# A change to a kernel

A Trainium2 kernel in raw Bass. Each change is traced through the code before it is run; then its result is given, and at the end why.

## The inputs

From the reference program:

~~~python
D_MODEL = 1024
BATCH = 1
SEQ = 256
DEPTH = 2
N_A = DEPTH // 2
N_B = DEPTH - N_A
CHUNK = 64
LEFT_CHUNKS = 8
BAND = (LEFT_CHUNKS + 1) * CHUNK
PAD = LEFT_CHUNKS * CHUNK
D_RNN = D_MODEL
LRU_BLOCKS = 8
LRU_BW = D_RNN // LRU_BLOCKS
CONV_W = 4
LRU_C = 8.0
N_HEADS = 16
HEAD_DIM = D_MODEL // N_HEADS
MAX_REL = 2 * CHUNK
MIN_REL = -(CHUNK - 1)
NREL = MAX_REL - MIN_REL + 1
D_FF = 4 * D_MODEL
EPS = 1e-6
DEPTH_2 = 1
MOBA_HEADS = 8
MOBA_HEAD_DIM = 64
MOBA_BLOCK = 256
MOBA_TOPK = 3
MOBA_QCHUNK = 64
SWA_Q_HEADS = 8
SWA_KV_HEADS = 2
SWA_HEAD_DIM = 64
SWA_WINDOW = 128
SWA_BLOCK = 128
MEM_HEADS = 4
MEM_HEAD_DIM = 128
MEM_LEN = 256
NUM_BUCKETS = 32
MAX_EXACT = NUM_BUCKETS // 2
REL_MAX_DISTANCE = 128
N_SELF_HEADS = MOBA_HEADS + SWA_Q_HEADS
FFN_HIDDEN = 2816
CONV_WIDTH = 3
RMS_EPS = 1e-6
MOBA_W = MOBA_HEADS * MOBA_HEAD_DIM
SWA_QW = SWA_Q_HEADS * SWA_HEAD_DIM
SWA_KVW = SWA_KV_HEADS * SWA_HEAD_DIM
MEM_W = MEM_HEADS * MEM_HEAD_DIM
_drawn_inputs = setup_inputs
def setup_inputs(seed=0):
    out = dict(first_inputs(seed))
    for name, value in second_inputs(seed + 1).items():
        if name != "x":
            out[name + "_2"] = value
    return out
def setup_inputs(seed=0):
    import zlib
    import numpy as np
    out = dict(_drawn_inputs(seed))
    spreads = {}
    factors = {'a_b_gate': 8.0,
     'kv_norm': 3.765,
     'k_norm': 8.0,
     'b_norm': 8.0,
     'b_q_norm': 8.0,
     'b_rel_bias': 6.947,
     'norm_ffn_post_2': 7.733,
     'norm_mem_2': 8.0,
     'swa_sinks_2': 33.808,
     'ffn_conv_b_2': 4.705,
     'norm_mix_post_2': 4.293,
     'rel_bias_2': 8.0,
     'w_branch_moba_2': 3.237,
     'w_branch_swa_2': 3.695}
    for name, (base, spread) in spreads.items():
        noise = np.random.default_rng([zlib.crc32(name.encode()), seed]).standard_normal(out[name].shape)
        drawn = base * np.exp(spread * noise) if base else spread * noise
        out[name] = __import__('jax').numpy.asarray(drawn.astype(out[name].dtype))
    for name, factor in factors.items():
        out[name] = (out[name] * factor).astype(out[name].dtype)
    return out
~~~

## The kernel

This version passes the check below. Parts that the changes do not touch are left out, as marked.

~~~python
from contextlib import ExitStack
import numpy as np
import concourse.bass as bass
from concourse import mybir
F32 = mybir.dt.float32
F32R = mybir.dt.float32r
ALU = mybir.AluOpType
ACT = mybir.ActivationFunctionType
AX_X = mybir.AxisListType.X
P = 128
T = 256
TT = T // P
# ... lines 13 to 18 left out
NREL = 192
MASKED = -1.0e30
LRU_C = 8.0
SLOTS = 4
LEAD = 3
UNIT = 2048
U_REC, U_GATE, U_LRU = [0, 1, 3, 5], [2, 4, 6, 8], 7
U_MEMK, U_MEMV, U_ROUT = 9, 11, 13
U_MLP0 = 17
U_K, U_Q, U_V, U_O = 49, 53, 57, 61
# ... lines 29 to 38 left out
G_REC, G_GATE, G_MEMK = [0, 2, 6, 10], [4, 8, 12, 14], 16
# ... lines 40 to 44 left out
def steps_of_units():
    n = []
    for u in range(N_UNITS):
        if u == U_LRU:
# ... lines 49 to 57 left out
            n.append(4 if any(v <= u < v + 2 for v in U_BR) else 2)
        elif u >= U_FFN:
            v = u - U_FFN
            n.append(2 if v < 2 or (v < N_UNITS - U_FFN - 1 and (v - 2) % 3 < 2) else 1)
        else:
            n.append(1)
# ... lines 64 to 73 stand in the diff
SQ_POST = [6, 8]
ROOTS = [2 * i for i in range(9)]
KO = [0, 4, 1, 5, 2, 6, 3, 7]
def bank_of(g):
    if g in [f + i for f in (G_REC[0], G_MLP0, G_MLP1, G_QMB, G_FFN) for i in range(2)]:
# ... lines 79 to 89 left out
def bass_blocks(nc, A, out):
# ... lines 91 to 95 left out
    a_in = A["a_w_in"][0]
    w_in2 = A["w_in_2"][0]
    w_kv = A["w_kv"]
    w_mem = A["w_mem_kv_2"][0]
# ... lines 100 to 102 left out
    w_units += [A["a_w_gate"][0].rearrange("k p n -> p k n"), gate_[3]]
    w_units += [cols(w_mem, KT, 256 * i) for i in range(2)]
    w_units += [rows(w_mem, 512 * i, 4, 512, 512) for i in range(2)]
    w_units += [rows(A["a_w_out"][0], 256 * i) for i in range(4)]
    def mlp_units(layer):
        up = [cols(A["w_up"][layer], KT, 256 * i) for i in range(16)]
        down = [rows(A["w_down"][layer], 256 * i) for i in range(16)]
# ... lines 110 to 115 left out
    w_units += [rows(A["b_w_q"][0], 256 * i) for i in range(4)]
    w_units += [rows(w_kv, 256 * i, 2, D, D) for i in range(4)]
    w_units += [rows(A["b_w_o"][0], 256 * i) for i in range(4)]
# ... lines 119 to 125 left out
    branch = lambda name: [rows(A[name][0], 0, 4, 512 * i, 512) for i in range(2)]
    w_units += gates2(0) + gates2(1) + branch("w_branch_moba_2") + gates2(2)
    w_units += branch("w_branch_swa_2") + branch("w_branch_mem_2")
    w_units += [rows(A["w_out_2"][0], 256 * i) for i in range(4)]
    up2, down2 = A["w_ffn_up_2"][0], A["w_ffn_down_2"][0]
# ... lines 131 to 137 left out
    with ctx:
        def sb(name, shape, dt=F32):
            return ctx.enter_context(nc.sbuf_tensor(name, shape, dt))
        def sem(name):
            return ctx.enter_context(nc.semaphore(name))
        bias_rows = nc.dram_tensor("bias_rows", [32, 384], F32, kind="Internal").ap()
        raw = sb("raw", [P, SLOTS, UNIT])
        whi = sb("whi", [P, SLOTS, UNIT], F32R)
        wlo = sb("wlo", [P, SLOTS, UNIT], F32R)
        res = sb("res", [P, TT, D])
        XA = sb("XA", [P, KT, 2, T], F32R)
# ... lines 149 to 156 left out
        sinks = sb("sinks", [P, 8])
# ... lines 158 to 170 left out
        PS = ctx.enter_context(nc.psum_tensor("PS", [P, 8, 512], F32))
        def area(o, n):
            return arena[:, o:o + n]
        S = [2048 * i for i in range(5)]
# ... lines 175 to 179 left out
        gate = area(S[2], 2048).rearrange("p (k n) -> p k n", k=8)
# ... lines 181 to 208 left out
        erow = area(S[2], 768).rearrange("p (k n) -> p k n", k=2)
        onehot = area(S[3], 384)
        relb = area(S[3] + 512, 16)
        s_landed = [sem(f"landed{i}") for i in range(SLOTS)]
        s_hi = sem("split_hi")
        s_lo = sem("split_lo")
        s_step = sem("pe_steps")
        s_evac = sem("group_evac")
# ... lines 217 to 220 left out
        s_ms, s_rms = sem("meansq_kq"), sem("rootmeansq_kq")
        s_xn, s_xnT = sem("xn_ready"), sem("xn_transposed")
        s_xhi, s_xlo = sem("x_hi"), sem("x_lo")
        s_chain = sem("dve_chain")
        s_achain = sem("act_chain")
        s_pchain = sem("pool_chain")
        s_const = sem("constants")
        s_ident = sem("identity")
        s_small, s_tables = sem("small_loads"), sem("pool_loads")
        s_x = sem("x_loaded")
        s_mem = sem("mem_loaded")
        s_vT, s_vec = sem("vectors_transposed"), sem("vectors_ready")
        s_e1, s_eps, s_e2 = sem("rel_rows"), sem("rel_psum"), sem("rel_rows2")
        s_ew = sem("bias_rows_written")
        s_b1l, s_b1 = sem("bias1_loaded"), sem("bias1_masked")
        s_b2l, s_b2 = sem("bias2_loaded"), sem("bias2_masked")
        s_sp0, s_sp1, s_spz, s_cc = sem("softplus_in"), sem("softplus_in2"), sem("softplus_exp"), sem("decay_scale")
# ... lines 238 to 240 left out
        s_a, s_q, s_sq, s_scan, s_gelu, s_y, s_yh, s_yl = (
# ... lines 242 to 263 left out
        def mlp_base(layer):
            return (U_MLP0, G_MLP0, 0) if layer == 0 else (U_MLP1, G_MLP1, 16)
        def out_of(H):
            return H // 2 if H < 32 else 16 + (H - 32)
        def ends_out(H):
            return H >= 32 or H % 2 == 1
        def attn_dst(o):
            return (XB, o) if o < 8 else (XB, (o - 8) % 8)
        N_SMALL = (11, 11)
        ubr = area(S[2], 1024).rearrange("p (b n) -> p b n", b=4)
        def xnT(bank, k):
            b = bank + 2 * (k // 4)
            return PS[:, b:b + 2, P * (k % 4):P * (k % 4) + P]
        def place_of(H):
            if H < 32:
                return prob3[:, H % 3, :], probT3[:, H % 2, :], H % 3
            return prob_me[:, H % 2, :], probT_me[:, H % 2, :], H % 3
        def score_bank(H):
            return 2 + H % 2
        def pt_bank(H):
            return 0 if H < 16 else 4 + H % 2
# ... lines 285 to 290 stand in the diff
        small_loads = []
        def small(dst, src):
            small_loads.append(lambda queue, done=s_small: queue.dma_start(dst, src).then_inc(done, 16))
        def vec(name, row, n):
            src = A[name].rearrange("a n -> (a n)") if len(A[name].shape) == 2 else A[name]
            small(rows_in[row:row + n, 0, :], src.rearrange("(k n) -> k n", n=P))
# ... lines 297 to 304 left out
        small(rows_in[R_CW:R_CW + 32, 0, :], A["a_conv_w"][0].rearrange("w (k n) -> (w k) n", n=P))
        vec("a_lambda", R_LAM, 8)
        small(rows_in[R_BG:R_BG + 16, 0, :], A["a_b_gate"][0].rearrange("b (k n) -> (b k) n", n=P))
        fw = A["ffn_conv_w_2"][0].rearrange("w (k n) -> (w k) n", n=P)
        small(rows_in[0:88, 1, :], fw[0:88])
        small(rows_in[0:44, 2, :], fw[88:132])
        small(rows_in[44:88, 2, :], A["ffn_conv_b_2"][0].rearrange("(k n) -> k n", n=P))
        for r, name in enumerate(("k_norm", "b_q_norm")):
            src = A[name] if r == 0 else A[name][0]
            for half_ in range(2):
                small(rows_in[r:r + 1, 3, 64 * half_:64 * half_ + 64], src.rearrange("(a n) -> a n", a=1))
        @block.sync
        def _(sp):
            sp.dma_start(res[:], A["x"][0].rearrange("(t p) n -> p t n", p=P)).then_inc(s_x, 16)
            def load(u, slot, value):
                if value is not None:
                    sp.wait_ge(s_lo, value)
                dst = raw[:, slot, :].rearrange("p (k n) -> p k n", k=w_units[u].shape[1])
                if u in U_SWQ:
                    for h in range(2):
                        sp.dma_start(dst[:, :, P * h:P * h + P], w_units[u][:, :, h, :]).then_inc(s_landed[slot], 16)
                    return
                sp.dma_start(dst, w_units[u]).then_inc(s_landed[slot], 16)
            for u in range(N_UNITS):
                load(u, u % SLOTS, u - SLOTS + 1 if u >= SLOTS else None)
                if u == 0:
                    for load_small in small_loads[7:14]:
                        load_small(sp)
                if u == 3:
                    sp.wait_ge(s_xnT, 1)
                    sp.dma_start(xn, A["mem_2"][0].rearrange("(t p) n -> p t n", p=P)).then_inc(s_mem, 16)
            for t in range(TT):
                sp.wait_ge(s_add, 4 * A_FFN + 2 * t + 2)
                sp.dma_start(out[0, P * t:P * t + P, :], res[:, t, :]).then_inc(s_out, 16)
            sp.wait_ge(s_out, 16 * TT)
        @block.gpsimd
        def _(pool):
            pool.memset(ident[:], 0.0).then_inc(s_ident, 1)
            pool.wait_ge(s_ident, 1)
            pool.affine_select(out=ident[:], in_=ident[:], compare_op=ALU.not_equal, fill=1.0, base=0,
                               pattern=[[-1, P]], channel_multiplier=1).then_inc(s_ident, 1)
            pool.memset(mhalf[:], -0.5).then_inc(s_const, 1)
            for load_small in small_loads[:7]:
                load_small(pool, s_tables)
            for dst, src in ((erow[0:16, 0, 65:65 + NREL], A["b_rel_bias"][0]), (relb[0:32, :], A["rel_bias_2"]),
                             (onehot[0:32, :], A["bucket_onehot"]), (sinks[:], A["swa_sinks_2"][0].partition_broadcast(P))):
                pool.dma_start(dst, src).then_inc(s_tables, 16)
            pool.wait_ge(s_const, 1)
            chain = [0]
            def link(ins):
                chain[0] += 1
                ins.then_inc(s_pchain, 1)
                pool.wait_ge(s_pchain, chain[0])
            def roots(b):
                for t in range(TT):
                    pool.wait_ge(s_ss, 4 * b + 2 * t + 2)
                    link(pool.tensor_scalar(ss[:, 4 + t:5 + t], ss[:, 2 * t:2 * t + 1], ss[:, 2 * t + 1:2 * t + 2], EPS,
                                            ALU.add, ALU.add))
                    pool.tensor_tensor(rstd[:, t:t + 1], ss[:, 4 + t:5 + t], mhalf[:, 0:1], ALU.pow).then_inc(s_rstd, 1)
            def toeplitz(dst, row0, heads):
                src = bass.AP(bias_rows.tensor, row0 * 384 + 1, [[1, P], [384, heads], [1, T]])
                return pool.dma_start(dst, src)
            roots(SQ_NORM[0])
            pool.wait_ge(s_sp1, 1)
            link(pool.tensor_tensor(sp_a[:], sp_b[:], sp_b[:], ALU.mult))
            TERMS = 9
            link(pool.tensor_scalar(cneg[:], sp_a[:], 2.0 / (2 * TERMS + 1), 2.0 / (2 * TERMS - 1), ALU.mult, ALU.add))
            for n in range(TERMS - 2, -1, -1):
                link(pool.tensor_tensor(cneg[:], cneg[:], sp_a[:], ALU.mult))
                link(pool.tensor_scalar(cneg[:], cneg[:], 1.0, 2.0 / (2 * n + 1), ALU.mult, ALU.add))
            link(pool.tensor_tensor(cneg[:], cneg[:], sp_b[:], ALU.mult))
# ... lines 376 to 379 left out
            pool.dma_start(bias_rows[0:16, :], erow[0:16, 0, :]).then_inc(s_ew, 16)
            pool.wait_ge(s_e2, 1)
            pool.dma_start(bias_rows[16:32, :], erow[0:16, 1, :]).then_inc(s_ew, 16)
            for k in range(KT):
# ... lines 384 to 386 left out
                pool.tensor_tensor(XB[:, k, 1, :], xc[:, k, :], XB[:, k, 0, :].bitcast(F32), ALU.subtract)\
# ... lines 388 to 390 left out
                v = ig[:, 4 * h:4 * h + 4, :]
                pool.tensor_tensor(v, v, xc[:, 4 * h:4 * h + 4, :], ALU.mult).then_inc(s_ix, 1)
            pool.wait_ge(s_ew, 32)
            roots(SQ_NORM[2])
            toeplitz(bias1, 0, 16).then_inc(s_b1l, 16)
# ... lines 396 to 401 stand in the diff
            pool.wait_ge(s_b2l, 16)
            pool.affine_select(out=bias1[:, :, 0:P], in_=bias1[:, :, 0:P], compare_op=ALU.is_ge, fill=MASKED,
                               base=1 - P, pattern=[[0, 16], [1, P]], channel_multiplier=1).then_inc(s_b2, 1)
            pool.affine_select(out=bias1[:, 8:16, P:T], in_=bias1[:, 8:16, P:T], compare_op=ALU.is_ge, fill=MASKED,
                               base=P - 2, pattern=[[0, 8], [-1, P]], channel_multiplier=-1).then_inc(s_b2, 1)
            roots(SQ_NORM[5])
            for b in (1, 2):
                if b == 2:
                    pool.wait_ge(s_pv, 36)
                    for i, name in enumerate(("norm_mix_post_2", "norm_ffn_post_2")):
                        pool.dma_start(gpost[:, i, :], A[name][0].partition_broadcast(P)).then_inc(s_gp, 16)
                for k in range(8):
                    g = G_BR[b] + k
                    pool.wait_ge(s_evac, g + 1)
# ... lines 416 to 420 left out
        def _(act):
# ... lines 422 to 426 left out
            def split(u, it=0, units=0, steps=0):
                if u is None or u >= N_UNITS:
                    return
                s = u % SLOTS
                act.wait_ge(s_landed[s], it * (16 * units // SLOTS) + LANDED(u))
                if u >= SLOTS:
                    act.wait_ge(s_step, it * steps + AFTER[u - SLOTS])
                if u in U_SWQ:
                    act.activation(swq(whi, s, 0)[0], swq(raw, s, 0)[1], ACT.Copy)
                    act.activation(swq(whi, s, 1)[0], swq(raw, s, 1)[1], ACT.Copy).then_inc(s_hi, 1)
                    return
                act.activation(whi[:, s, :], raw[:, s, :], ACT.Copy).then_inc(s_hi, 1)
            def evac(g, step, dst, func=ACT.Copy, scale=1.0):
                act.wait_ge(s_step, step)
                act.activation(dst, PS[:, bank_of(g), 0:T], func, scale=scale).then_inc(s_evac, 1)
            def unit_a(u, g, dsts, func=ACT.Copy, scale=1.0):
                split(u + LEAD)
                for m, dst in enumerate(dsts):
                    evac(g + m, BEFORE(u) + m + 1, dst, func, scale)
            def unit_b(u):
                split(u + LEAD)
            def squares(b, src, ready):
                for i, (t, c, bank) in enumerate(pieces()):
                    ready(i)
                    v = PS[:, bank, :] if src is None else src[:, t, 512 * c:512 * c + 512]
                    junk = xn[:, t, 512 * c:512 * c + 512] if src is None else PS[:, bank, :]
# ... lines 453 to 457 left out
            def norm(n, src, outs, ready, bank=0):
                squares(SQ_NORM[n], src, ready)
                norm_hi(n, outs, bank)
            def norm_hi(n, outs, bank=0):
# ... lines 462 to 464 left out
                i = 0
                for X, row in outs:
                    for k in KO:
                        if i >= 2:
                            act.wait_ge(s_xlo, NORM_HI[n] + i - 1)
                        act.activation(X[:, k, 0, :].rearrange("p (t n) -> p t n", t=TT), xnT(bank, k), ACT.Copy,
                                       scale=vecs[:, row + k:row + k + 1]).then_inc(s_xhi, 1)
                        i += 1
            for load_small in small_loads[14:]:
                load_small(act)
            squares(SQ_NORM[0], res, lambda i: act.wait_ge(s_x, 16))
            split(0)
            norm_hi(0, [(XA, R_ANORM)])
            split(1)
            split(2)
            act.wait_ge(s_sp0, 1)
            act.activation(sp_b[:], sp_a[:], ACT.Exp, scale=-1.0).then_inc(s_spz, 1)
            def rec_unit(i):
                u, g = U_REC[i], G_REC[i]
                split(u + LEAD)
                for m, k in enumerate((2 * i, 2 * i + 1)):
                    act.wait_ge(s_step, BEFORE(u) + m + 1)
                    v = PS[:, bank_of(g + m), 0:T]
                    act.activation(xrec[:, k, 3:3 + T], v, ACT.Copy)
                    act.activation(xc[:, k, :], v, ACT.Identity, scale=vecs[:, R_CW + 24 + k:R_CW + 25 + k],
                                   bias=vecs[:, R_CB + k:R_CB + k + 1]).then_inc(s_evac, 1)
# ... lines 491 to 494 left out
            def gate_unit(i):
                unit_a(U_GATE[i], G_GATE[i], [gate[:, 2 * i + m, :] for m in range(2)], ACT.Gelu_apprx_tanh)
# ... lines 497 to 501 left out
            conv_hi(1)
            rec_unit(2)
            gate_unit(1)
            conv_hi(2)
            squares(SQ_NORM[1], xn, lambda i: act.wait_ge(s_mem, 16))
# ... lines 507 to 515 stand in the diff
                ins.then_inc(s_lru, 1)
            split(U_GATE[3] + LEAD)
            act.wait_ge(s_lru, 8)
            act.wait_ge(s_cc, 1)
            def decays(h):
                for n in range(4 * h, 4 * h + 4):
                    act.activation(av[:, n, :], rg[:, n, :], ACT.Exp, scale=cneg[:, n:n + 1]).then_inc(s_a, 1)
                for n in range(4 * h, 4 * h + 4):
                    act.activation(rg[:, n, :], rg[:, n, :], ACT.Tanh, scale=cpos[:, n:n + 1]).then_inc(s_a, 1)
            decays(0)
            norm_hi(1, [(XB, R_MEM)], bank=4)
            decays(1)
# ... lines 528 to 535 stand in the diff
            for k in range(2):
                act.wait_ge(s_y, k + 1)
                act.activation(XA[:, 4 * k:4 * k + 4, 0, :], xc[:, 4 * k:4 * k + 4, :], ACT.Copy).then_inc(s_yh, 1)
            unit_b(U_MEMV + 1)
            for i in range(4):
                unit_b(U_ROUT + i)
            def mlp(layer):
                u0, g0, _ = mlp_base(layer)
                st0 = BEFORE(u0)
                def hid(j, it=0):
                    act.wait_ge(s_evac, it * 4 + g0 + 2 * j + 2)
                    act.activation(XB[:, 2 * (j % 2):2 * (j % 2) + 2, 0, :], up[:, j % 2], ACT.Copy).then_inc(s_hh, 1)
                def relu(g, dst, step, it=0):
                    act.wait_ge(s_step, it * 6 + step)
                    act.activation(dst, PS[:, bank_of(g), 0:T], ACT.Relu).then_inc(s_relu, 1)
# ... lines 551 to 569 left out
            for i in range(4):
                unit_b(U_K + i)
# ... lines 572 to 583 left out
            unit_b(U_Q)
            kq_square(0)
            unit_b(U_Q + 1)
            kq_root(0)
            unit_b(U_Q + 2)
            kq_evac(0)
            unit_b(U_Q + 3)
            unit_b(U_V)
            kq_square(1)
            unit_b(U_V + 1)
            kq_root(1)
            unit_b(U_V + 2)
            kq_evac(1)
            unit_b(U_V + 3)
            def values_out():
                act.wait_ge(s_step, AFTER[U_V + 3])
# ... lines 600 to 603 left out
            def exps(H):
# ... lines 605 to 616 left out
                if 24 <= H < 32:
                    ins = act.activation(ssink[:, r, :], snmax[:, r, :], ACT.Exp, bias=sinks[:, H - 24:H - 23])
# ... lines 619 to 625 left out
            def attn_hi(H):
# ... lines 627 to 631 left out
                if o >= 8:
                    if (o - 8) % 4 == 0 and o >= 16:
                        act.wait_ge(s_step, AFTER[U_BR[0] + 1])
                act.activation(X[:, k, 0, :], PS[:, out_bank(H), 0:T], ACT.Copy).then_inc(s_ohi, 1)
            exps(0)
            exps(1)
            values_out()
# ... lines 639 to 649 stand in the diff
            mlp(1)
            norm(5, res, [(XA, R_MIX)], added(A_MLP1))
            two = lambda v, i: [v[:, 2 * i + m, :] for m in range(2)]
            for i in range(2):
                unit_a(U_QKV + i, G_QMB + 2 * i, two(qT_mb, i), scale=0.125)
            for i in range(2):
                unit_a(U_QKV + 2 + i, G_KMB + 2 * i, two(kT_mb, i))
            for i in range(2):
                unit_b(U_QKV + 4 + i)
            for i in range(2):
                unit_a(U_QKV + 6 + i, G_QSW + 2 * i, two(qT_sw, i), scale=0.125)
            unit_a(U_QKV + 8, G_KSW, [kT_sw])
            for i in range(2):
                unit_a(U_QKV + 9 + i, G_QME + 2 * i, two(qT_me, i), scale=float(P) ** -0.5)
            def gates(b, k, H, last):
# ... lines 665 to 668 left out
                evac(G_G2[b] + k, BEFORE(U_G2[b]) + k + 1, g_br[b][:, k, :], ACT.Tanh, 0.5)
# ... lines 670 to 683 left out
            act.wait_ge(s_evac, G_G2[2])
# ... lines 685 to 693 left out
            for i in range(4):
                unit_b(U_OUT2 + i)
            def product(i_product, u_last):
                return lambda i: act.wait_ge(*((s_tok, 3 * i_product + i + 1) if i < 3 else (s_step, AFTER[u_last])))
            squares(SQ_POST[0], None, product(A_OUT2, U_OUT2 + 3))
            norm(6, res, [(XA, R_FFN)], added(A_OUT2))
            def ffn_evac(u, g0, e, j):
                for m in range(2):
                    f, c = 2 * e + m, e * 22 + 2 * j + m
                    act.wait_ge(s_step, BEFORE(u) + m + 1)
                    v = PS[:, bank_of(g0 + m), 0:T]
                    act.activation(fu[:, f, 2:2 + T], v, ACT.Copy)
                    act.activation(fc[:, f, :], v, ACT.Identity, scale=fvec[:, 1, c:c + 1],
                                   bias=fvec[:, 1, 44 + c:45 + c]).then_inc(s_evac, 1)
            for j in range(FFN_STEPS):
# ... lines 709 to 715 left out
                act.activation(fc[:, 0:2, :], fc[:, 0:2, :], ACT.Gelu_apprx_tanh).then_inc(s_gelu2, 1)
# ... lines 717 to 723 left out
        def _(pe):
            def group(g, slot, m, view, ktiles, X, it=0, groups=0, k0=0, xready=None):
                if g >= ring_of(g):
                    pe.wait_ge(s_evac, it * groups + g - ring_of(g) + 1)
                hi, lo = view(whi, slot), view(wlo, slot)
                for i, k in enumerate(KO if ktiles == KT else range(ktiles)):
                    if xready is not None:
                        pe.wait_ge(s_xlo, xready + i + 1)
# ... lines 732 to 735 left out
                ins.then_inc(s_step, 1)
            def have(u, it=0, units=0):
                pe.wait_ge(s_lo, it * units + u + 1)
            def unit_a(u, g, X=XA, xready=None):
                have(u)
                for m in range(2):
                    group(g + m, u % SLOTS, m, W8, KT, X, xready=xready if m == 0 else None)
            def tokens(slot, view, ktiles, X, k0, bank, n, first, last, c0=0, width=512, pieces_=False):
                hi, lo = view(whi, slot), view(wlo, slot)
# ... lines 745 to 748 left out
                if last and pieces_:
# ... lines 750 to 756 left out
                    ins.then_inc(s_step, 1)
# ... lines 758 to 764 left out
                ins.then_inc(s_step, 1)
            def layer_b(u, X, bank=4, pieces_=True, ready=None):
                for i in range(4):
# ... lines 768 to 770 left out
                    tokens((u + i) % SLOTS, W2, 2, X, 2 * i, bank, 2, i == 0, i == 3, pieces_=pieces_)
            def norm_T(n, bank=0):
                for t in range(TT):
                    pe.wait_ge(s_xn, 2 * n + t + 1)
                    for k in range(KT):
                        ins = pe.transpose(PS[:, bank + t + 2 * (k // 4), P * (k % 4):P * (k % 4) + P],
                                           xn[:, t, P * k:P * k + P], ident[:])
                ins.then_inc(s_xnT, 1)
            pe.wait_ge(s_ident, 2)
            norm_T(0)
            pe.wait_ge(s_small, 16 * N_SMALL[0])
            pe.wait_ge(s_tables, 16 * N_SMALL[1])
            pe.transpose(PS[:, 6, 0:P], rows_in[:, 0, :], ident[:])
            for r in range(2):
                pe.transpose(PS[:, 6, P + 88 * r:P + 88 * r + 88], rows_in[0:88, 1 + r, :], ident[0:88, 0:88])
            pe.transpose(PS[:, 6, 384:386], rows_in[0:2, 3, :], ident[0:2, 0:2]).then_inc(s_vT, 1)
            pe.matmul(PS[0:16, 7, 0:384], relb[0:32, :], onehot[0:32, :], start=True, stop=True).then_inc(s_eps, 1)
            unit_a(U_REC[0], G_REC[0], xready=NORM_HI[0])
            unit_a(U_REC[1], G_REC[1])
            for i in range(2):
                unit_a(U_GATE[i], G_GATE[i])
                unit_a(U_REC[2 + i], G_REC[2 + i])
            unit_a(U_GATE[2], G_GATE[2])
            have(U_LRU)
# ... lines 795 to 800 stand in the diff
                    w, wl = W8(whi, s)[:, n, P * e:P * e + P], W8(wlo, s)[:, n, P * e:P * e + P]
                    dst = PS[:, 4 + n % 4, T * e:T * e + T]
                    pe.matmul(dst, w, XB[:, n, 0, :], start=(e == 0), stop=False, skip_group_check=True)
# ... lines 804 to 810 stand in the diff
                unit_a(U_MEMK + i, G_MEMK + 2 * i, X=XB, xready=NORM_HI[1] if i == 0 else None)
            for i in range(2):
                have(U_MEMV + i)
                if i == 0:
                    pe.wait_ge(s_evac, G_MEMK + 2)
                tokens((U_MEMV + i) % SLOTS, W4, 4, XB, 4 * i, 0, 1, i == 0, i == 1)
            layer_b(U_ROUT, XA, ready=lambda i: pe.wait_ge(s_yl, i // 2 + 1))
            def mlp(layer):
                u0, g0, p0 = mlp_base(layer)
                unit_a(u0, g0, xready=NORM_HI[2 if layer == 0 else 4])
                def down(i, j, first=False, last=False, it=0):
                    have(u0 + 2 + 2 * i if not last else u0 + MLP_UNITS - 1, it, 4)
                    pe.wait_ge(s_hl, it * 2 + p0 + j + 1)
                    s = (u0 + 2 + 2 * i if not last else u0 + MLP_UNITS - 1) % SLOTS
                    tokens(s, W2, 2, XB, 2 * (j % 2), 4, 2, first, last, pieces_=True)
                def up_(i, it=0):
                    u = u0 + 1 + 2 * i
                    have(u, it, 4)
                    for m in range(2):
                        group(g0 + 2 * i + 2 + m, u % SLOTS, m, W8, KT, XA, it, 4)
# ... lines 831 to 845 left out
            layer_b(U_K, XA, pieces_=False, ready=lambda i: pe.wait_ge(s_xlo, NORM_HI[3] + (3, 7, 8, 8)[i]))
            pe.wait_ge(s_xlo, NORM_HI[3] + 16)
# ... lines 848 to 858 left out
            for i in range(3):
                have(U_V + i)
                tokens((U_V + i) % SLOTS, W2, 2, XA, 2 * i, 4, 2, i == 0, False)
            kq_T(1)
            have(U_V + 3)
            def score(H):
                bank = score_bank(H)
                if H in (32, 33):
                    pe.wait_ge(s_evac, G_BR[0] + H - 25)
# ... lines 868 to 915 left out
            def part(u, i, k, t, X, opens=False):
                hi, lo = W2(whi, u % SLOTS), W2(wlo, u % SLOTS)
# ... lines 918 to 923 left out
            for k in range(2):
                for t in range(TT):
                    ins = part(U_V + 3, 3, k, t, XA)
# ... lines 927 to 930 left out
            ins.then_inc(s_step, 1)
            for H in range(16):
                if H + 2 < 16:
                    score(H + 2)
                if H >= 4:
                    i, k, t = (H - 4) // 4, (H - 4) // 2 % 2, H % 2
                    if t == 0:
                        have(U_O + i)
                        pe.wait_ge(s_olo, 2 * i + k + 1)
                    ins = part(U_O + i, i, k, t, XB, opens=i == 0 and k == 0)
                    if k and t:
                        ins.then_inc(s_step, 1)
# ... lines 943 to 948 left out
            have(U_O + 3)
            pe.wait_ge(s_olo, 8)
            tokens((U_O + 3) % SLOTS, W2, 2, XB, 6, 4, 2, False, True, pieces_=True)
# ... lines 952 to 954 left out
            for i in range(2):
                unit_a(U_QKV + i, G_QMB + 2 * i, xready=NORM_HI[5] if i == 0 else None)
            for i in range(2):
                unit_a(U_QKV + 2 + i, G_KMB + 2 * i)
            for i in range(2):
                have(U_QKV + 4 + i)
                tokens((U_QKV + 4 + i) % SLOTS, W4, 4, XA, 4 * i, 6, 1, i == 0, i == 1)
            for i in range(2):
                unit_a(U_QKV + 6 + i, G_QSW + 2 * i)
            u = U_QKV + 8
            have(u)
            group(G_KSW, u % SLOTS, 0, W8, KT, XA)
            hi, lo = W8(whi, u % SLOTS), W8(wlo, u % SLOTS)
# ... lines 968 to 973 left out
            ins.then_inc(s_step, 1)
            for i in range(2):
                unit_a(U_QKV + 9 + i, G_QME + 2 * i)
            pe.wait_ge(s_evac, G_QME + 4)
            pe.wait_ge(s_bev, B_VSW + 1)
            def gates(b, k, H, last):
# ... lines 980 to 983 left out
                group(G_G2[b] + k, u % SLOTS, k % 2, W8, KT, XA)
# ... lines 985 to 988 left out
            def branch(b, k):
# ... lines 990 to 993 left out
                group(G_BR[b] + k, u % SLOTS, k % 4, W4, 4, XB, k0=4 * (b % 2))
# ... lines 995 to 1014 left out
            def up2_(j):
                u = U_FFN if j == 0 else U_FFN + 2 + 3 * (j - 1)
                unit_a(u, G_FFN + 4 * j, xready=NORM_HI[6] if j == 0 else None)
                unit_a(u + 1, G_FFN + 4 * j + 2)
            def down2(j):
# ... lines 1020 to 1022 left out
                tokens(u % SLOTS, W2, 2, XB, 2 * (j % 2), 4, 2, j == 0, j == FFN_STEPS - 1, pieces_=True)
# ... lines 1024 to 1029 left out
        def _(dve):
            chain = [0]
            def link(ins):
                chain[0] += 1
                ins.then_inc(s_chain, 1)
                dve.wait_ge(s_chain, chain[0])
            def split(u, it=0, units=0):
                if u is None or u >= N_UNITS:
# ... lines 1038 to 1043 stand in the diff
                                                ALU.subtract)
                    ins.then_inc(s_lo, 1)
                    return
                dve.tensor_tensor(wlo[:, s, :], raw[:, s, :], whi[:, s, :].bitcast(F32), ALU.subtract).then_inc(s_lo, 1)
            def norm(n, src, outs, late=None, bank=0):
                for t in range(TT):
                    dve.wait_ge(s_rstd, ROOTS[SQ_NORM[n]] + t + 1)
                    dve.tensor_scalar(xn[:, t, :], src[:, t, :], rstd[:, t:t + 1], None, ALU.mult).then_inc(s_xn, 1)
                if outs:
                    norm_lo(n, outs, bank, late)
            def norm_lo(n, outs, bank=0, late=None):
                i = NORM_HI[n]
                for o, (X, row) in enumerate(outs):
                    if o == 1:
                        split(late)
                    for k in KO:
# ... lines 1060 to 1062 left out
                        dve.scalar_tensor_tensor(lo, xnT(bank, k), vecs[:, row + k:row + k + 1], hi.bitcast(F32),
                                                 ALU.mult, ALU.subtract).then_inc(s_xlo, 1)
                if late is not None and len(outs) == 1:
                    split(late)
            def add_out(product, u_last):
                for i, (t, c, bank) in enumerate(pieces()):
                    dve.wait_ge(*((s_tok, 3 * product + i + 1) if i < 3 else (s_step, AFTER[u_last])))
# ... lines 1070 to 1082 left out
            dve.tensor_tensor(sp_a[:], lam, sp_c[:], ALU.max).then_inc(s_sp0, 1)
            link(dve.tensor_scalar(sp_c[:], sp_c[:], 0.0, None, ALU.max))
            split(1)
            split(2)
            dve.wait_ge(s_spz, 1)
            link(dve.tensor_scalar(sp_a[:], sp_b[:], 2.0, None, ALU.add))
            link(dve.reciprocal(sp_a[:], sp_a[:]))
            dve.tensor_tensor(sp_b[:], sp_b[:], sp_a[:], ALU.mult).then_inc(s_sp1, 1)
            dve.wait_ge(s_tables, 16 * N_SMALL[1])
            dve.tensor_copy(erow[0:16, 0, 0:65], erow[0:16, 0, 65:66].to_broadcast([16, 65])).then_inc(s_e1, 1)
            dve.tensor_copy(erow[0:16, 0, 65 + NREL:384],
                            erow[0:16, 0, 64 + NREL:65 + NREL].to_broadcast([16, 384 - 65 - NREL])).then_inc(s_e1, 1)
            dve.wait_ge(s_eps, 1)
            dve.tensor_copy(erow[0:16, 1, :], PS[0:16, 7, 0:384]).then_inc(s_e2, 1)
            def conv(i):
                dve.wait_ge(s_evac, G_REC[i] + 2)
                for w in range(3):
                    for k in (2 * i, 2 * i + 1):
# ... lines 1101 to 1107 left out
            split(U_REC[0] + LEAD)
            conv(0)
            split(U_REC[1] + LEAD)
            conv(1)
            for i in range(2):
                split(U_GATE[i] + LEAD)
                split(U_REC[2 + i] + LEAD)
                conv(2 + i)
            norm(1, xn, [])
            split(U_GATE[2] + LEAD)
            split(U_LRU + LEAD)
            split(U_GATE[3] + LEAD)
# ... lines 1120 to 1129 left out
                dve.wait_ge(s_ix, h + 1)
                link(dve.tensor_tensor(half(ig, h), half(ig, h), half(rg, h), ALU.mult))
                for k in range(4 * h, 4 * h + 4):
                    ins = dve.tensor_tensor_scan(rg[:, k, :], av[:, k, :], ig[:, k, :], 0.0, ALU.mult, ALU.add)
                link(ins)
# ... lines 1135 to 1141 stand in the diff
                dve.wait_ge(s_yh, k + 1)
                dve.tensor_tensor(XA[:, 4 * k:4 * k + 4, 1, :], xc[:, 4 * k:4 * k + 4, :],
                                  XA[:, 4 * k:4 * k + 4, 0, :].bitcast(F32), ALU.subtract).then_inc(s_yl, 1)
            split(U_MEMV + 1 + LEAD)
            dve.wait_ge(s_step, AFTER[U_MEMV + 1])
# ... lines 1147 to 1150 left out
            def mlp(layer):
                u0, g0, p0 = mlp_base(layer)
                def relu2(g, dst, it=0):
                    dve.wait_ge(s_relu, it * 4 + 2 * p0 + g - g0 + 1)
                    dve.scalar_tensor_tensor(dst, PS[:, bank_of(g), 0:T], 0.0, dst, ALU.max, ALU.mult).then_inc(s_evac, 1)
                def hid_lo(j, it=0):
                    dve.wait_ge(s_hh, it * 2 + p0 + j + 1)
                    k = 2 * (j % 2)
                    dve.tensor_tensor(XB[:, k:k + 2, 1, :], up[:, j % 2], XB[:, k:k + 2, 0, :].bitcast(F32),
                                      ALU.subtract).then_inc(s_hl, 1)
# ... lines 1161 to 1180 left out
            def kq_out(r, u_last, bank):
                dve.wait_ge(s_step, AFTER[u_last])
# ... lines 1183 to 1196 left out
            split(U_Q + LEAD)
            kq_out(0, U_K + 3, 4)
            kq_norm(0)
            for i in range(1, 4):
                split(U_Q + i + LEAD)
            split(U_V + LEAD)
            kq_out(1, U_Q + 3, 0)
            kq_norm(1)
            for i in range(1, 4):
                split(U_V + i + LEAD)
            def row_max(H):
                pr, _, r = place_of(H)
                bank = score_bank(H)
                dve.wait_ge(s_S, H + 1)
                if H < 32:
                    if H >= 3:
                        dve.wait_ge(s_pt, H - 2)
# ... lines 1214 to 1224 left out
                if 24 <= H < 32:
                    link(dve.tensor_scalar(smax[:, r, :], smax[:, r, :], sinks[:, H - 24:H - 23], None, ALU.max))
# ... lines 1227 to 1236 left out
            def attn_lo(H):
# ... lines 1238 to 1242 left out
                dve.tensor_tensor(X[:, k, 1, :], PS[:, out_bank(H), 0:T], X[:, k, 0, :].bitcast(F32), ALU.subtract)\
                   .then_inc(s_olo, 1)
            dve.wait_ge(s_b1, 1)
            row_max(0)
            row_max(1)
            for H in range(16):
# ... lines 1249 to 1256 stand in the diff
            add_out(A_O, U_O + 3)
            norm(4, res, [(XA, R_MLP + 8)], late=U_O + 3 + LEAD)
            mlp(1)
            norm(5, res, [(XA, R_MIX)], late=U_MLP1 + MLP_UNITS - 1 + LEAD)
            for i in range(6):
                split(U_QKV + i + LEAD)
            dve.wait_ge(s_step, AFTER[U_QKV + 5])
# ... lines 1264 to 1266 left out
            dve.wait_ge(s_step, AFTER[U_QKV + 8])
# ... lines 1268 to 1280 left out
            def branch(b, k):
                g = G_BR[b] + k
                dve.wait_ge(s_step, BEFORE(U_BR[b]) + k + 1)
                dve.wait_ge(s_evac, g)
                if 8 * b + k >= 12:
                    dve.wait_ge(s_sum, 8 * b + k - 11)
                dst = merged[:, k, :] if b == 0 else ubr[:, g % 4, :]
                dve.scalar_tensor_tensor(dst, g_br[b][:, k, :], 1.0, PS[:, bank_of(g), 0:T], ALU.add, ALU.mult)\
                   .then_inc(s_evac, 1)
# ... lines 1290 to 1304 left out
            def merged_lo(k):
                dve.wait_ge(s_mh, k + 1)
                dve.scalar_tensor_tensor(XA[:, 4 * k:4 * k + 4, 1, :], merged[:, 4 * k:4 * k + 4, :], 0.5,
                                         XA[:, 4 * k:4 * k + 4, 0, :].bitcast(F32), ALU.mult, ALU.subtract)\
# ... lines 1309 to 1333 left out
            def conv2(g0, e, j):
                dve.wait_ge(s_evac, g0 + 2)
# ... lines 1336 to 1343 left out
            for j in range(FFN_STEPS):
# ... lines 1345 to 1353 left out
                dve.tensor_tensor(XB[:, k:k + 2, 1, :], fc[:, 0:2, :], XB[:, k:k + 2, 0, :].bitcast(F32),
                                  ALU.subtract).then_inc(s_fl, 1)
# ... lines 1356 to 1358 left out
def bucket_onehot():
# ... lines 1360 to 1364 left out
_INS = ['x', 'a_norm', 'a_w_in', 'a_conv_w', 'a_conv_b', 'a_w_gate', 'a_b_gate', 'a_lambda', 'a_w_out', 'kv_norm',
        'w_kv', 'k_norm', 'b_norm', 'b_w_q', 'b_q_norm', 'b_rel_bias', 'b_w_o', 'mlp_norm', 'w_up', 'w_down', 'mem_2',
        'norm_mix_pre_2', 'norm_mix_post_2', 'norm_ffn_pre_2', 'norm_ffn_post_2', 'norm_mem_2', 'w_in_2', 'rel_bias_2',
        'swa_sinks_2', 'w_mem_kv_2', 'w_branch_moba_2', 'w_branch_swa_2', 'w_branch_mem_2', 'w_out_2', 'w_ffn_up_2',
        'ffn_conv_w_2', 'ffn_conv_b_2', 'w_ffn_down_2']
def kernel(**inputs):
# ... lines 1371 to 1375 left out
    arrays, A = {}, {}
    for name in _INS + ['bucket_onehot']:
        a = bucket_onehot() if name == 'bucket_onehot' else _np.asarray(inputs[name])
        a = _np.ascontiguousarray(a)
        arrays[f"in_{name}"] = a
        A[name] = nc.dram_tensor(f"in_{name}", a.shape, _mybir.dt.from_np(a.dtype), kind="ExternalInput").ap()
    out = nc.dram_tensor("out_0", (1, 256, 1024), _mybir.dt.float32, kind="ExternalOutput").ap()
    bass_blocks(nc, A, out)
    r = _run(nc, [arrays], core_ids=[0])
    return r.results[0]["out_0"]
~~~

## The check

Each version is built for the chip and then run in the instruction-level simulator with its race detector on. The run must end, and the outputs must be finite and agree with the reference within bounds. A version can fail by a data race, a semaphore race, a deadlock, NaN or inf, wrong values, a read of memory that it has not written, or a refusal by the build. The simulator fills memory that was never written with NaN and refuses most reads of bytes that still belong to an earlier tile. The race detector takes semaphore waits and drains, with what follows from them, as order. Queue order serves between TensorE's matmuls and transposes, except in the row-tile case below; on another engine it does not order a compute instruction's write after an earlier compute instruction's read, whatever the distance. It also counts as data races, when nothing orders them, two engines on one PSUM bank and 32-partition quadrant, reads included; two matmuls from different row tiles of one tiling mode into one bank and quadrant; and two Pool instructions in which different Q7 cores both read or both write the same 16 partitions, the cores being counted from each operand's start partition. A wait on an engine's compute instruction covers its earlier compute instructions. Most reads of SBUF or PSUM bytes last written under another tensor's name are refused, padding included.

## Change 1, to the kernel above

~~~diff
--- before.py
+++ after.py
@@ -64,10 +64,11 @@
     return n
 STEPS = steps_of_units()
 AFTER = [sum(STEPS[:u + 1]) for u in range(N_UNITS)]
+AFTER[U_LRU] = AFTER[U_GATE[3]]
 def LANDED(u):
     return 16 * (u // SLOTS + 1) + 16 * sum(v <= u and v % SLOTS == u % SLOTS for v in U_SWQ)
 def BEFORE(u):
-    return AFTER[u - 1] if u else 0
+    return sum(STEPS[:u])
 B_MEMV, B_K, B_Q, B_V, B_VMB, B_VSW = range(6)
 A_ROUT, A_MLP0, A_O, A_MLP1, A_OUT2, A_FFN = range(6)
 SQ_NORM = [0, 1, 2, 3, 4, 5, 7]
@@ -285,6 +286,7 @@
         def out_bank(H):
             return 1 if H < 16 else 6 + out_of(H) % 2
         SPLIT_AT = {1: U_O, 8: U_O + 1, 12: U_O + 2}
+        POOL_SPLIT = [u + LEAD for u in (U_V + 3, U_O, U_O + 1, U_O + 2)]
         def pieces(bank0=4):
             return [(t, c, bank0 + 2 * t + c) for t in range(TT) for c in range(2)]
         NORM_HI = [8 * n + (8 if n > 3 else 0) for n in range(8)]
@@ -396,6 +398,11 @@
             pool.wait_ge(s_b1l, 16)
             pool.memset(bias1[0:CHUNK, :, 0:CHUNK], MASKED).then_inc(s_b1, 1)
             roots(SQ_NORM[3])
+            for u in POOL_SPLIT:
+                pool.wait_ge(s_lo, u)
+                pool.wait_ge(s_hi, u + 1)
+                pool.tensor_tensor(wlo[:, u % SLOTS, :], raw[:, u % SLOTS, :], whi[:, u % SLOTS, :].bitcast(F32),
+                                   ALU.subtract).then_inc(s_lo, 1)
             pool.wait_ge(s_Sfree, 16)
             toeplitz(bias1, 16, 16).then_inc(s_b2l, 16)
             roots(SQ_NORM[4])
@@ -507,9 +514,12 @@
             rec_unit(3)
             gate_unit(2)
             conv_hi(3)
-            split(U_LRU + LEAD)
             for n in range(8):
-                act.wait_ge(s_step, BEFORE(U_LRU) + n + 1)
+                if n == 4:
+                    split(U_LRU + LEAD)
+                    for m in range(2):
+                        evac(G_GATE[3] + m, BEFORE(U_LRU) + 5 + m, gate[:, 6 + m, :])
+                act.wait_ge(s_step, BEFORE(U_LRU) + n + (1 if n < 4 else 3))
                 for e, dst in enumerate((rg, ig)):
                     ins = act.activation(dst[:, n, :], PS[:, 4 + n % 4, T * e:T * e + T], ACT.Sigmoid,
                                          bias=vecs[:, R_BG + 2 * n + e:R_BG + 2 * n + e + 1])
@@ -528,8 +538,7 @@
             for h in range(2):
                 act.wait_ge(s_q, h + 1)
                 act.activation(rg[:, 4 * h:4 * h + 4, :], rg[:, 4 * h:4 * h + 4, :], ACT.Sqrt).then_inc(s_sq, 1)
-            for m in range(2):
-                evac(G_GATE[3] + m, BEFORE(U_GATE[3]) + m + 1, gate[:, 6 + m, :], ACT.Gelu_apprx_tanh)
+            act.activation(gate[:, 6:8, :], gate[:, 6:8, :], ACT.Gelu_apprx_tanh).then_inc(s_gelu, 1)
             for i in range(2):
                 unit_a(U_MEMK + i, G_MEMK + 2 * i, [kT_me[:, 2 * i + m, :] for m in range(2)])
             unit_b(U_MEMV)
@@ -639,11 +648,11 @@
             for H in range(16):
                 if H + 2 < 16:
                     exps(H + 2)
-                if H in SPLIT_AT:
-                    unit_b(SPLIT_AT[H])
                 probs_out(H)
                 if H:
                     attn_hi(H - 1)
+                if H in SPLIT_AT:
+                    unit_b(SPLIT_AT[H])
             attn_hi(15)
             unit_b(U_O + 3)
             norm(4, res, [(XA, R_MLP + 8)], added(A_O))
@@ -795,6 +804,8 @@
             s = U_LRU % SLOTS
             for n in range(8):
                 pe.wait_ge(s_cl, n + 1)
+                if n == 4:
+                    unit_a(U_GATE[3], G_GATE[3])
                 if n >= 4:
                     pe.wait_ge(s_lru, n - 3)
                 for e in range(2):
@@ -804,7 +815,6 @@
                     pe.matmul(dst, w, XB[:, n, 1, :], start=False, stop=False, skip_group_check=True)
                     ins = pe.matmul(dst, wl, XB[:, n, 0, :], start=False, stop=(e == 1), skip_group_check=True)
                 ins.then_inc(s_step, 1)
-            unit_a(U_GATE[3], G_GATE[3])
             pe.wait_ge(s_lru, 8)
             norm_T(1, bank=4)
             for i in range(2):
@@ -1038,6 +1048,8 @@
                     return
                 s = u % SLOTS
                 dve.wait_ge(s_hi, it * units + u + 1)
+                if u - 1 in POOL_SPLIT:
+                    dve.wait_ge(s_lo, u)
                 if u in U_SWQ:
                     for j in range(2):
                         ins = dve.tensor_tensor(swq(wlo, s, j)[0], swq(raw, s, j)[1], swq(whi, s, j)[0].bitcast(F32),
@@ -1135,7 +1147,7 @@
             for i in range(2):
                 split(U_MEMK + i + LEAD)
             for h in range(2):
-                dve.wait_ge(s_evac, G_GATE[1 + 2 * h] + 2)
+                dve.wait_ge(*((s_evac, G_GATE[1] + 2) if h == 0 else (s_gelu, 1)))
                 dve.tensor_tensor(half(xc, h), half(rg, h), half(gate, h), ALU.mult).then_inc(s_y, 1)
             split(U_MEMV + LEAD)
             for k in range(2):
@@ -1249,8 +1261,6 @@
                 norm_probs(H)
                 if H + 2 < 16:
                     row_max(H + 2)
-                if H in SPLIT_AT:
-                    split(SPLIT_AT[H] + LEAD)
                 if H:
                     attn_lo(H - 1)
             attn_lo(15)
~~~

### Trace

1. Hunks in order.
 - Constants: `AFTER[U_LRU] = AFTER[U_GATE[3]]`; `BEFORE` becomes a plain prefix sum.
 - `POOL_SPLIT = [u + LEAD for u in (U_V + 3, U_O, U_O + 1, U_O + 2)]` is new.
 - Pool: a loop over `POOL_SPLIT` waits on `s_lo` and `s_hi`, writes a `wlo` slot and increments `s_lo`.
 - ACT LRU loop: `split(U_LRU + LEAD)` and the evacuation of gate groups 14 and 15 move to `n == 4`, with new `s_step` numbers.
 - ACT: Gelu runs in place on `gate[:, 6:8, :]`, incrementing `s_gelu`.
 - ACT attention loop: `unit_b(SPLIT_AT[H])` moves below `attn_hi`.
 - PE: `unit_a(U_GATE[3], ...)` moves to `n == 4` of the LRU loop.
 - DVE `split`: an extra wait on `s_lo` if `u - 1 in POOL_SPLIT`.
 - DVE: the second `s_y` product waits on `s_gelu`.
 - DVE attention loop: `split(SPLIT_AT[H] + LEAD)` is removed.

2. Step numbers. Units 0 to 6 give two steps each, so `BEFORE(7)` is 14. The PE now issues LRU n=0..3 (steps 15..18), groups 14 and 15 (19, 20), then n=4..7 (21..24). ACT waits 14+n+1 = 15..18 for n<4, 14+5+m = 19 and 20 for the gates, and 14+n+3 = 21..24 for n>=4. All agree. With 8 LRU steps and 2 gate steps, `BEFORE(9)` is 24, which fits `unit_a(U_MEMK...)`.

3. Is unit 7's slot protected? Unit 7 sits in slot 3, and the LRU matmuls read it until step 24. ACT `split(11)` waits `AFTER[7]`, now 24. `split(12)` takes slot 0 after unit 8 and waits `AFTER[8]` = 24. `split(10)` takes slot 2 and waits `AFTER[6]` = 14. Each covers its last reader. For `BEFORE(8)` the prefix sum gives 22, not the altered 24.

4. Can the moved gate unit deadlock? The PE at n=4 needs `s_lo` >= 9. DVE `split(8)` comes from `split(U_REC[3] + LEAD)`, ahead of `norm(1, xn, [])`, and ACT's half is in `rec_unit(3)`, ahead of the loop. ACT reaches its n=4 branch after steps 15..18, which need nothing from `split(10)`. The PE's later `pe.wait_ge(s_lru, n - 3)` asks for 1 at n=4, and ACT gives that at n=0. DVE's `split(10)` waits for `s_hi` 11 behind work already issued. No cycle appears in the printed waits.

5. Do groups 14 and 15 share a PSUM bank with the LRU outputs in banks 4..7? `bank_of` is partly left out. In the old order these groups stayed unevacuated across `norm_T(1, bank=4)`, which writes banks 4..7, and were read correctly afterwards. Their banks are therefore outside 4..7. The earlier evacuation is on other banks than the LRU writes.

6. Is the in-place Gelu ordered after the Copy on the same engine? ScalarE issue order alone is not enough for a read after a write. ACT's own `act.wait_ge(s_lru, 8)` stands between, and the last four increments it needs belong to ACT instructions after the copies. That covers them. The DVE product on half 1 reads `gate[:, 4:8]`; the `s_gelu` wait covers the Gelu and all earlier ACT evacuations. Other uses of `s_gelu`, if any, are in left-out lines. The arena offset of `gate[:, 6:8]` is 1536..2047 within S[2], above `erow`'s 768.

7. ACT's moved `unit_b`. At H=1 it issues `split(64)` after `attn_hi(0)`. It waits on landing and on `AFTER[60]`, which the PE signals before its own attention loop. H=8 and H=12 issue units 65 and 66, waiting on `AFTER[61]` and `AFTER[62]`. The PE finishes `part(U_O, ...)` at H=7 and the next unit at H=11, with ACT's outputs up to o=3 and o=7 at most as input. ACT has by then issued `attn_hi(7)` and `attn_hi(11)`, so no wait is seen to turn round.

8. Pool's units. `U_V` is 57 and `U_O` is 61, so `POOL_SPLIT` = [60+3, 61+3, 62+3, 63+3] = [63, 64, 65, 66]. The instruction reads `raw` and `whi` and writes `wlo`, all SBUF, with no PSUM operand, so the PSUM rule does not bar it from Pool. `s_hi` >= u+1 covers ACT's earlier wait for the PE's readers of the slot.

9. Which DVE splits were removed? `SPLIT_AT` = {1: 61, 8: 62, 12: 63}; with LEAD these are units 64, 65 and 66. That is three units, while Pool took four. Who handled 63? DVE still has, after `kq_norm(1)`, `for i in range(1, 4): split(U_V + i + LEAD)`, giving 61, 62 and 63. No hunk touches that loop: the surrounding hunks at old 1135 and 1249 both carry an offset of +12, so nothing between them changed.

10. Does DVE `split(63)` return early? The guard is `if u is None or u >= N_UNITS`. The new line is `if u - 1 in POOL_SPLIT`; for u=63, u-1 is 62, absent, so there is not even a wait. DVE waits `s_hi` >= 64, writes `wlo[:, 3, :]` (63 % 4 = 3) and increments `s_lo`.

11. Pool for u=63 waits `s_lo` >= 63, met when DVE's `split(62)` ends, and `s_hi` >= 64, met by ACT's `unit_b(U_V + 3)`. It then writes the same `wlo[:, 3, :]`. Neither engine waits for the other's write of unit 63. Both subtractions become ready on the same ACT increment. The two writes are unordered on every schedule in which neither happens to wait for the other, and no printed wait supplies the order.

12. Consequences behind it. `s_lo` gets two increments for unit 63. The value 64 can come from either engine, so `have(63)` may pass with the other write still going over the slot the PE reads. Every later `s_lo` threshold also passes one unit early: the PE's `have(u)`, sync's `raw` reload, Pool's own waits for 64, 65 and 66, and DVE's wait for 67. That is a semaphore race as well, but those increments land only at completion, after the conflicting writes have run. The values written are equal, so wrong numbers would not be the first sign.

13. Weighing. The gate and LRU reordering closes in the printed lines. The split hand-over does not: unit 63 is split by both DVE and Pool, into one slot, with no order. The first fault expected is the write-against-write conflict on `wlo` slot 3. The ambiguous `s_lo` count ranks second, and early reads of weights follow from it. The forecast is a data race.

Verdict before the run: it fails with a data race (chance of passing: 3 in 100).

### Result

The version failed with a data race.

~~~text
RaceCondition: Single-core race (core 0)
WRITE(wlo) without proper synchronization with prior op WRITE(wlo) which is DVE instruction #237, but this WRITE is only synchronized with DVE instructions through #236.
Prior Instruction I-8078 : DVE TensorTensor wait:S[split_hi]>=64 out=[dt.float32r@wlo_set+6144:[[8192, 128], [1, 2048]]] in=[dt.float32@raw_set+6144:[[8192, 128], [1, 2048]], dt.float32@whi_set+6144:[[8192, 128], [1, 2048]]] op=AluOpType.subtract  update:S[split_lo]++1
Current Instruction I-517 :  PL TensorTensor wait:S[split_hi]>=64 out=[dt.float32r@wlo_set+6144:[[8192, 128], [1, 2048]]] in=[dt.float32@raw_set+6144:[[8192, 128], [1, 2048]], dt.float32@whi_set+6144:[[8192, 128], [1, 2048]]] op=AluOpType.subtract  update:S[split_lo]++1
~~~

## Trying a fix

Steps 9 to 11 found it: DVE #237 and Pool I-517 both wait `split_hi` >= 64 and write `wlo` at offset 6144, slot 3 of unit 63. One owner is needed; ending the DVE loop at unit 62 keeps Pool's hand-over of four units.

~~~diff
--- before.py
+++ after.py
@@ -1215,5 +1215,5 @@
             kq_out(1, U_Q + 3, 0)
             kq_norm(1)
-            for i in range(1, 4):
+            for i in range(1, 3):
                 split(U_V + i + LEAD)
             def row_max(H):
~~~

DVE now ends at unit 62, giving `s_lo` 63; Pool adds 64 to 67 for units 63 to 66, and DVE unit 67 waits for 67. Every unit has one increment and the counts are ordered. The new risk is a DVE access in left-out attention lines that leaned on the removed `s_hi` >= 64 wait, or a later fault of the moved splits. Neither shows in the printed lines, so a pass is likely. Chance of passing: 85 in 100.

The patched version passed the check.

The run confirms one writer for unit 63 and shows no second fault behind it, in the simulator only; the patched version was not run on a chip. The patch cures the fault, adds no wait and gives up no part of the change: Pool keeps its four units. The pass is of all hunks together, so it proves no single hunk alone. The DVE access that the forecast feared brought no failure.

## Why change 1 failed

The deciding rule comes from the check: writes by two engines to the same bytes need a wait between them, equal values or not. Before the change, by the printed lines, DVE alone wrote the `wlo` half of each split (ACT wrote `whi`), so no second engine wrote `wlo`.

By the code a chip would be harmed too (not run). `s_lo` stays one too high, so `have(64)`, which asks for 65, can pass before `wlo` of unit 64 is written. The reload of unit 68, which also waits for 65, can overwrite `raw` before unit 64 is split. The engines run independently, as the architecture page of the Trainium skill says.

The trace in hindsight. The forecast of the trace was right. Steps 8 to 11 decided it, and they hold. Step 7 is loose: by the printed `s_olo` waits, units 61 and 62 need outputs only up to o=1 and o=3, and `attn_hi(11)` gives only o=5, so it would not have covered the o=7 named there. Step 5 inferred the banks of groups 14 and 15 because most of `bank_of` is left out. Step 6 left other uses of `s_gelu` open, and step 7 rested partly on left-out attention lines. The patched version carries all of these parts and passed, so none of them fails the check. The second fault in step 12, the surplus `s_lo` increment, is gone in the patched version along with the DVE split.

To carry over. When work on numbered units moves from one engine to another, list the unit numbers each engine handles after the change, loops outside the diff included, and check that each unit appears exactly once, with one increment of the shared counter.
